# A change to a kernel

A Trainium2 kernel in raw Bass. Each change is traced through the code before it is run; then its result is given, and at the end why.

## The inputs

From the reference program:

~~~python
D_MODEL = 1024
BATCH = 1
SEQ = 256
DEPTH = 2
CTX_LEN = 256
GRID_W = 64
FOURIER_WIDTH = D_MODEL // 4
FOURIER_GROUPS = 4
FOURIER_GROUP_DIM = FOURIER_WIDTH // FOURIER_GROUPS
POOL_WINDOWS = (2, 4, 8, 16)
POOL_WIDTH = D_MODEL // 4
POOL_GROUP_DIM = POOL_WIDTH // len(POOL_WINDOWS)
HEAD_DIM = 64
Q_WIDTH = D_MODEL // 2
N_HEADS = Q_WIDTH // HEAD_DIM
N_KV_HEADS = N_HEADS // 4
GQA_GROUP = N_HEADS // N_KV_HEADS
KV_WIDTH = N_KV_HEADS * HEAD_DIM
ROPE_THETA = 10000.0
ROPE_AX_FREQS = HEAD_DIM // 4
Q_BLOCK = 128
N_BRANCHES = 3
OFF_P = FOURIER_WIDTH
OFF_Q = OFF_P + POOL_WIDTH
OFF_K = OFF_Q + Q_WIDTH
OFF_V = OFF_K + KV_WIDTH
OFF_G = OFF_V + KV_WIDTH
IN_COLS = OFF_G + N_BRANCHES * D_MODEL
PEER_HEADS = 8
PEER_KEYS = 128
PEER_EXPERTS = PEER_KEYS * PEER_KEYS
PEER_TOPK = 16
PEER_KEY_DIM = 128
PEER_QDIM = 2 * PEER_KEY_DIM
PEER_CHUNK = 128
EPS = 1e-6
MIX_WIDTH = 2 * D_MODEL
BLOCK = 128
SWA_HEADS = (MIX_WIDTH // 4) // HEAD_DIM
SWA_WINDOW = 128
def setup_inputs(seed=0):
    out = dict(first_inputs(seed))
    for name, value in second_inputs(seed + 1).items():
        if name != "x":
            out[name + "_2"] = value
    return out
def setup_inputs(seed=0):
    import zlib
    import numpy as np
    out = dict(_drawn_inputs(seed))
    spreads = {}
    factors = {'ctx': 2.732,
     'norm_mix': 4.743,
     'pool_scale': 6.209,
     'q_norm': 8.0,
     'k_norm': 8.0,
     'norm_ffn': 3.415,
     'swa_sinks_2': 8.0,
     'ssm_norm_w_2': 3.658,
     'norm_xq_w_2': 8.0,
     'norm_mem_w_2': 8.0}
    for name, (base, spread) in spreads.items():
        noise = np.random.default_rng([zlib.crc32(name.encode()), seed]).standard_normal(out[name].shape)
        drawn = base * np.exp(spread * noise) if base else spread * noise
        out[name] = jnp.asarray(drawn.astype(out[name].dtype))
    for name, factor in factors.items():
        out[name] = (out[name] * factor).astype(out[name].dtype)
    return out
~~~

## The kernel

This version passes the check below. Parts that the changes do not touch are left out, as marked.

~~~python
from contextlib import ExitStack
from itertools import islice
import numpy as np
import concourse.bass as bass
from concourse import mybir
from concourse.alu_op_type import AluOpType as ALU
ACT = mybir.ActivationFunctionType
F32 = mybir.dt.float32
U32 = mybir.dt.uint32
I32 = mybir.dt.int32
AX = mybir.AxisListType.X
P = 128
DM = 1024
KD = DM // P
# ... lines 15 to 39 left out
class Signal:
    def __init__(self, nc, name):
        self.sem = nc.alloc_semaphore(name)
        self.total = 0
        self.base = 0
        self.watch = None
    def one(self, by=1):
        self.total += by
        return self.sem, by
    def at(self, n):
        if self.watch:
            self.watch(n)
        return self.sem, self.base + n
# ... lines 53 to 72 left out
    ch = np.arange(64)
# ... lines 74 to 77 left out
    inv = (10000.0 ** (-np.arange(16, dtype=np.float32) / 16)).astype(np.float32)
# ... lines 79 to 86 left out
    inv = (1.0 / (10000.0 ** (np.arange(0, 64, 2, dtype=np.float32) / 64))).astype(np.float32)
# ... lines 88 to 90 left out
def build_kernel(nc, io, out):
# ... lines 92 to 96 left out
    turned = area("turned", KD * 512)
# ... lines 98 to 116 left out
    soft = area("soft", 512)
    psum = nc.alloc_psum_tensor("psum", [P, 8, 512], F32)
    ident, ones, iota16 = common[:, 0:128], common[:, 128:256], common[:, 256:272]
    def signal(name):
        return Signal(nc, name)
    products = signal("products")
    read_v, read_a = signal("read_v"), signal("read_a")
    step_v, step_a = signal("step_v"), signal("step_a")
    ready_v, ready_a, ready_g = signal("ready_v"), signal("ready_a"), signal("ready_g")
    filled, emptied = signal("filled"), signal("emptied")
    gated, scaled = signal("gated"), signal("scaled")
# ... lines 128 to 144 left out
    def open_stage():
        for s in every:
            s.base = s.total
    def chain(eng, step, ins):
        ins.then_inc(*step.one())
        eng.wait_ge(*step.now())
# ... lines 151 to 173 left out
        for b, (c0, c1) in enumerate(((0, 512), (512, 1024), (1024, 1280))):
# ... lines 175 to 203 left out
        c0, n = 512 * W2_END, W2_TOKEN_COLS - 512 * W2_END
# ... lines 205 to 207 left out
        for half in range(2):
# ... lines 209 to 315 left out
    def hosted():
        return host[0] and host[0].block
# ... lines 318 to 329 left out
    def run_stage(tensor=None, vector=None, scalar=None, sync=None):
# ... lines 331 to 449 left out
        def vector(dve):
            dve.memset(columns, 0.0).then_inc(*step_v.one())
            dve.wait_ge(*step_v.now())
            for a, rows in enumerate(heights):
                dve.wait_ge(*products.at(a + 1))
                c0 = a * P if a < 2 else 2 * P
                chain(dve, step_v, dve.tensor_copy(columns[:, c0:c0 + rows], psum[:, a, 0:rows]))
            for name in ("conv_w_2", "conv_b_2"):
                c0, n = where[name]
                chain(dve, step_v, dve.tensor_scalar(columns[:, c0:c0 + n], columns[:, c0:c0 + n], HALVED, None, ALU.mult))
# ... lines 460 to 535 left out
        c0 = where["ada_b"][0] + 48 * l
# ... lines 537 to 545 left out
        rows = soft[0:2, 0:512]
# ... lines 547 to 745 left out
        before = read_a.now()
        def tensor(pe):
            if hosted():
                pe.wait_ge(*before)
            for i in range(len(gate_list)):
                if i % 4 == 0:
                    yield 0
                pe.wait_ge(*ready_v.at(i + 1))
                pe.matmul(psum[:, i // 4, 128 * (i % 4):128 * (i % 4) + 128], ones, diag[i % 3],
                          start=True, stop=True).then_inc(*products.one())
        def vector(dve):
            for i, (w, s, k) in enumerate(gate_list):
                if i >= 3:
                    dve.wait_ge(*products.at(i - 2))
                dve.tensor_scalar(diag[i % 3], ident, mods_v[:, 8 * (2 + 3 * w) + k, s:s + 1], None, ALU.mult).then_inc(*ready_v.one())
        def scalar(act):
            for q in range(len(gate_list) // 4):
                act.wait_ge(*products.at(4 * q + 4))
                w, s, k = gate_list[4 * q]
                act.copy(gate_row(w, s)[:, P * k:P * k + 512], psum[:, q, :]).then_inc(*read_a.one())
# ... lines 766 to 771 left out
        def vector(dve):
            dve.wait_ge(sums.summed.sem, ADA_BLOCKS - ADA_FIRST)
            chain(dve, step_v, dve.tensor_tensor(
                out=mods_v[:, 16:48, :], in0=psum[:, 6, 32:96].rearrange("p (j s) -> p j s", s=2),
                in1=ada_bias(0, 16, 48, 2), op=ALU.add))
            gates(dve)
            make_gain(dve, 0, 1, 2)
# ... lines 779 to 788 left out
        chain(dve, step_v, dve.tensor_tensor(out=mods_v[:, j0:j1, 0:1], in0=raw[:, j0:j1, 0:1],
                                             in1=ada_bias(1, j0, j1, 1), op=ALU.add))
    def rest_of_second(sums, j0, j1, count):
        open_stage()
        def vector(dve):
            add_rest_of_second(dve, sums, j0, j1, count)
            make_gain(dve, 1, 1, 1)
        run_stage(vector=vector)
# ... lines 797 to 802 left out
        def vector(dve):
            for j0, j1, ns in ((0, 16, 2), (16, 24, 1)):
                chain(dve, step_v, dve.tensor_copy(mods_v[:, j0:j1, 0:ns], second_mods[:, j0:j1, 0:ns]))
            gates(dve)
            make_gain(dve, 1, 0, 2)
# ... lines 808 to 824 left out
    def norm_stage(tiles, gain, shift, place=None, sync=None):
        open_stage()
        n, nb = len(tiles), banks()
        def scalar(act):
            for i, t in enumerate(tiles):
                act.activation(mixed_v[:, t, :], stream[:, t, :], ACT.Square,
                               accum_out=stats[:, t:t + 1]).then_inc(*ready_a.one())
            for g in range(2 * n) if hosted() else range(1, 2 * n, 2):
                yield g + 1
                act.wait_ge(*products.at(g + 1))
                for q in range(4):
                    k, t = 4 * (g % 2) + q, tiles[g // 2]
                    ins = act.activation(turned_s[t // 2 if place is None else place][:, k, (t % 2) * P:(t % 2) * P + P], psum[:, g % nb, q * P:q * P + P], ACT.Identity,
                                         scale=gain(k, t), bias=shift(k, t) if shift else 0.0)
                ins.then_inc(*read_a.one())
        def vector(dve):
            for i0 in range(0, n, 2):
                t = tiles[i0]
                yield 5.0
                dve.wait_ge(*ready_a.at(i0 + 2))
                inverse_root(dve, stats[:, 16 + t:18 + t], stats[:, t:t + 2], stats[:, 32:38], DM)
                for t in tiles[i0:i0 + 2]:
                    dve.tensor_scalar(mixed_v[:, t, :], stream[:, t, :], stats[:, 16 + t:17 + t], None,
                                      ALU.mult).then_inc(*ready_v.one())
# ... lines 849 to 858 left out
        def tensor(pe):
            for g in range(2 * n):
                t = tiles[g // 2]
                yield g + 1
                pe.wait_ge(*ready_v.at(g // 2 + 1))
                if g >= nb:
                    pe.wait_ge(*(read_v if g % 2 == 0 else read_a).at((g - nb) // 2 + 1))
                for q in range(4):
                    k = 4 * (g % 2) + q
                    mm = pe.transpose(psum[:, g % nb, q * P:q * P + P], mixed_v[:, t, k * P:k * P + P], ident)
                mm.then_inc(*products.one())
# ... lines 870 to 873 left out
        def tensor(pe):
            for g, (sources, _) in enumerate(groups):
                yield g + 1
                if g >= nb and hosted():
                    pe.wait_ge(*read_a.at(g - nb + 1))
                elif g >= nb:
                    pe.wait_ge(*(read_v if g % 2 == 0 else read_a).at((g - nb) // 2 + 1))
                for q, src in enumerate(sources):
                    mm = pe.transpose(psum[:, g % nb, q * P:q * P + P], src, ident)
                mm.then_inc(*products.one())
# ... lines 884 to 898 left out
        def scalar(act):
            for g in range(len(groups)) if hosted() else range(1, len(groups), 2):
                yield g + 1
                act.wait_ge(*products.at(g + 1))
                for c0, w, dst, scale in groups[g][1]:
                    src = psum[:, g % nb, c0:c0 + w]
                    if len(dst.shape) == 3:
                        src = src.rearrange("p (a b) -> p a b", a=dst.shape[1])
                    ins = act.activation(dst, src, ACT.Copy, scale=scale)
                ins.then_inc(*read_a.one())
        run_stage(tensor, vector, scalar, sync)
    class RawTurn:
# ... lines 911 to 914 left out
        def tensor(self, pe):
            for i, (half, t) in enumerate(self.groups):
                for q in range(4):
                    k = 4 * half + q
                    mm = pe.transpose(psum[:, i, q * P:q * P + P], stream[:, t, k * P:k * P + P], ident)
                mm.then_inc(*products.one())
        def await_half(self, pe, half):
# ... lines 922 to 928 left out
        def vector(self, dve):
            for i, (half, t) in enumerate(self.groups[:-1]):
                dve.wait_ge(*products.at(i + 1))
                for q in range(4):
                    k = 4 * half + q
                    ins = dve.tensor_scalar(self.home[:, k, t * P:t * P + P], psum[:, i, q * P:q * P + P],
                                            self.gain(k, t), None, ALU.mult)
                ins.then_inc(*read_v.one())
            dve.wait_ge(*ready_a.at(2))
        def scalar(self, act):
            if len(self.tiles) > 1:
                self.squares(act)
            i, (half, t) = self.count - 1, self.groups[-1]
            act.wait_ge(*products.at(i + 1))
            for q in range(4):
                k = 4 * half + q
                ins = act.activation(self.home[:, k, t * P:t * P + P], psum[:, i, q * P:q * P + P], ACT.Copy, scale=self.gain(k, t))
            ins.then_inc(*read_a.one())
            if len(self.tiles) == 1:
                self.squares(act)
        def squares(self, act):
            for t in range(2):
                act.activation(mixed_v[:, t, :], stream[:, t, :], ACT.Square,
                               accum_out=stats[:, t:t + 1]).then_inc(*ready_a.one())
# ... lines 953 to 955 left out
    def roots_ahead(copies=()):
        def vector(dve):
            inverse_root(dve, roots, stats[:, 0:2], stats[:, 32:38], DM)
            for t in range(2):
                dve.tensor_scalar(roots_diag[:, t, :], ident, roots[:, t:t + 1], None, ALU.mult).then_inc(*ready_v.one())
            dve.wait_ge(*filled.at(1))
            chain(dve, emptied, dve.tensor_copy(roots_row, psum[:, 7, 0:256]))
        def scalar(act):
            act.wait_ge(*ready_v.at(2))
            for dst, src, t in copies:
                act.activation(dst, src, ACT.Copy, scale=roots[:, t:t + 1])
        def tensor(pe):
            pe.wait_ge(*ready_v.at(2))
            for t in range(2):
                mm = pe.matmul(psum[:, 7, t * P:t * P + P], ones, roots_diag[:, t, :], start=True, stop=True)
            mm.then_inc(*filled.one())
        return vector, scalar, tensor
    def linear_stage(jobs, beside=None, sync=None, ahead=None, turn=None):
# ... lines 974 to 976 left out
        for job in jobs:
            keys, kind, items, lhs, dst = job
# ... lines 979 to 981 left out
        order = {"v": turn.count - 1 if turn else 0, "a": 1 if turn else 0}
# ... lines 983 to 989 left out
        def product(g):
            return products.at((turn.count if turn else 0) + after(g) + 1)
        def tensor(pe):
# ... lines 993 to 995 left out
            for job in jobs:
                keys, kind, items, lhs, dst = job
# ... lines 998 to 1008 left out
                for j, w in enumerate(weights):
                    pe.wait_ge(*landing[len(used)])
                    for q, it in enumerate(items):
# ... lines 1012 to 1015 left out
                        if ahead and len(ahead) > 2 and b == 7:
                            pe.wait_ge(*emptied.at(1))
# ... lines 1018 to 1039 left out
        def vector(dve):
# ... lines 1041 to 1047 left out
            for g, (job, it, e) in enumerate(groups):
# ... lines 1049 to 1052 left out
                dve.wait_ge(*product(g))
# ... lines 1054 to 1068 left out
                else:
                    d = dst(it)
                    scale = 1.0
                    if isinstance(d, tuple):
                        d, scale = d
                    if job[1] == "scaled":
                        dve.scalar_tensor_tensor(out=d, in0=psum[:, g % nb, 0:256], scalar=scale, in1=roots_row,
                                                 op0=ALU.mult, op1=ALU.mult).then_inc(*read_v.one())
                        continue
                    dve.tensor_scalar(d, psum[:, g % nb, 0:d.shape[1]], scale, None, ALU.mult).then_inc(*read_v.one())
        def scalar(act):
# ... lines 1080 to 1084 left out
            for g, (job, it, e) in enumerate(groups):
                if e != "a":
                    continue
# ... lines 1088 to 1090 left out
                act.wait_ge(*product(g))
                d = job[4](it)
                scale = 1.0
                if isinstance(d, tuple):
                    d, scale = d
                act.activation(d, psum[:, g % nb, 0:d.shape[1]], ACT.Copy, scale=scale).then_inc(*read_a.one())
            for _ in others:
                pass
        run_stage(tensor, vector, scalar, sync)
# ... lines 1100 to 1103 left out
    sims_area = proj[:, 3072:7168]
    row_slots = ([lent[:, DM * u:DM * u + DM] for u in range(4)]
                 + [turned[:, DM * u:DM * u + DM] for u in range(2)]
# ... lines 1107 to 1110 left out
    four_t, pool_t, attn_t = ([v[:, c0:c1, :] for v in lifted_s] for c0, c1 in ((0, 2), (2, 4), (4, 8)))
# ... lines 1112 to 1114 left out
    def branch_stage(l, s):
        open_stage()
        units = range(2)
        turned_f = mixed[:, 2048 * s:2048 * s + 1024].rearrange("p (u n) -> p u n", u=2)
        pooled = mixed[:, 2048 * s + 1024:2048 * s + 1536].rearrange("p (u n) -> p u n", u=2)
        def tensor(pe):
            for u, ch in enumerate(units):
                yield 2 * u + 1
                for i, table in enumerate((c_len, s_len)):
                    for k in range(2):
# ... lines 1125 to 1133 stand in the diff
                mm.then_inc(*products.one())
            for u, ch in enumerate(units):
                yield 2 * len(units) + 2 * u + 1
                pe.wait_ge(*read_v.at(u + 1))
                pe.matmul(psum[:, 2 * u, 0:256], c_ch, turned_f[:, u, 0:256], start=True, stop=False)
                pe.matmul(psum[:, 2 * u, 0:256], s_ch, turned_f[:, u, 256:512], start=False, stop=True).then_inc(*products.one())
                pe.wait_ge(*read_a.at(u + 1))
                pe.matmul(psum[:, 2 * u + 1, 0:256], pool_blocks[:, (2 * l + ch) * P:(2 * l + ch + 1) * P], pooled[:, u, :],
                          start=True, stop=True).then_inc(*products.one())
        def vector(dve):
            for u in range(len(units)):
                yield 4.0
                dve.wait_ge(*products.at(2 * u + 1))
                dve.tensor_copy(turned_f[:, u, :], psum[:, 2 * u, :]).then_inc(*read_v.one())
            for u, ch in enumerate(units):
                yield 4.0
                dve.wait_ge(*products.at(2 * len(units) + 2 * u + 1))
                dve.tensor_copy(four_t[s][:, ch, :], psum[:, 2 * u, 0:256]).then_inc(*read_v.one())
        def scalar(act):
            for u in range(len(units)):
                yield 2 * u + 2
                act.wait_ge(*products.at(2 * u + 2))
                act.copy(pooled[:, u, :], psum[:, 2 * u + 1, 0:256]).then_inc(*read_a.one())
            for u, ch in enumerate(units):
                yield 2 * len(units) + 2 * u + 2
                act.wait_ge(*products.at(2 * len(units) + 2 * u + 2))
                act.activation(pool_t[s][:, ch, :], psum[:, 2 * u + 1, 0:256], ACT.Copy,
                               scale=column("pool_scale", 2 * l + ch)).then_inc(*read_a.one())
        run_stage(tensor, vector, scalar)
    def rotated(t):
        return sims_area[:, 2816 + 640 * (t % 2):3456 + 640 * (t % 2)]
    def rotate_stage(*args):
        open_stage()
        run_stage(vector=rotate_work(*args))
    def rotate_work(l, tiles, base, cos, sin, axes, gains):
        f = HD // (2 * axes)
        work = ([sims_area[:, 1536 + 640 * i:2176 + 640 * i] for i in range(2)] if gains else
# ... lines 1171 to 1173 left out
        def halves(v):
            return v.rearrange("p (h c d) -> p h c d", h=2, d=HD)
        def vector(dve):
            for t in tiles:
# ... lines 1178 to 1183 left out
                if gains:
                    a = work[0].rearrange("p (h d) -> p h d", d=HD)[:, h0:10, :]
                    chain(dve, step_v, dve.tensor_tensor(out=a, in0=xh, in1=xh, op=ALU.mult))
                    chain(dve, step_v, dve.tensor_reduce(stats[:, h0:10], a, AX, ALU.add))
# ... lines 1188 to 1191 left out
                    if h0 == 0:
                        q = x[:, 0:512]
                        chain(dve, step_v, dve.tensor_tensor(
                            out=q.rearrange("p (h d) -> p h d", d=HD) if t < 2 else paired(dst[:, 0:512]),
                            in0=q.rearrange("p (h d) -> p h d", d=HD) if t < 2 else halves(q),
# ... lines 1197 to 1202 left out
                if t < 2:
                    a, b = work[0], work[1]
                    c, s = cos[:, t, :], sin[:, t, :]
                    chain(dve, step_v, dve.tensor_tensor(out=a.rearrange("p (h d) -> p h d", d=HD), in0=xh,
                                                         in1=c.unsqueeze(1).broadcast_to([P, 10, HD]), op=ALU.mult))
                    xv = x.rearrange("p (h a b f) -> p h a b f", h=10, a=axes, b=2)
                    bv = b.rearrange("p (h a b f) -> p h a b f", h=10, a=axes, b=2)
                    sv = s.rearrange("p (a b f) -> p a b f", a=axes, b=2)
                    for side in range(2):
                        chain(dve, step_v, dve.tensor_tensor(
                            out=bv[:, :, :, side, :], in0=xv[:, :, :, 1 - side, :],
                            in1=sv[:, :, side, :].unsqueeze(1).broadcast_to([P, 10, axes, f]), op=ALU.mult))
                    chain(dve, step_v, dve.tensor_tensor(out=paired(dst[:, 0:512]), in0=halves(a[:, 0:512]),
                                                         in1=halves(b[:, 0:512]), op=ALU.add))
# ... lines 1217 to 1222 stand in the diff
        n = len(units)
        pieces = sum(len(tiles) for _, tiles, _, _ in filler) * KD
        def due(i):
            return pieces * min(i + 1, n) // n
        def fill(pe):
            g = 0
            for key, tiles, lhs, _ in filler:
                w = take(pe, key)
                for t in tiles:
                    if g >= 2:
                        pe.wait_ge(*emptied.at(g - 1))
# ... lines 1234 to 1242 left out
        def empty(act):
            g = 0
            for key, tiles, _, store in filler:
                for t in tiles:
                    act.wait_ge(*filled.at(g + 1))
                    store(act, t, psum[:, 6 + g % 2, :]).then_inc(*emptied.one())
                    g += 1
                    yield
        s_buf, p_buf, t_buf = ([temps[:, w * i:w * i + w] for i in range(i0, i0 + m)]
                               for i0, m, w in ((0, 2, wide), (2, 3, wide), (5, 2, wide)))
# ... lines 1253 to 1260 left out
        def product(j, mk):
            return psum[mk["p0"]:mk["p0"] + mk["np"], deep + 2 + j % 2, mk["c0"]:mk["c0"] + mk["w"]]
        def maxima(i):
            return 1 if i == 0 else 2 * i
        def divided(i):
            return 2 * i + 3 if i < n - 1 else 2 * n
        def tensor(pe):
            filling, done = fill(pe), 0
            for i in range(n + 3):
                if i < n:
                    u = units[i]
                    yield nth_product(i, 0)
                    if i >= deep:
                        pe.wait_ge(*ready_a.at(i - deep + 1))
                    for j, (a, b) in enumerate(u["scores"]):
# ... lines 1276 to 1280 left out
                if 0 <= i - 2 < n:
                    j = i - 2
                    yield nth_product(j, 1)
                    if hosted():
                        pe.wait_ge(*scaled.at(j + 1))
                    else:
                        pe.wait_ge(*ready_v.at(divided(j)))
# ... lines 1288 to 1292 left out
                if i >= 3:
# ... lines 1294 to 1296 left out
                    if j >= 2:
                        pe.wait_ge(*(emptied if hosted() else read_v).at(j - 1))
                    kt = units[j]["keys"] // P
                    for mk in units[j]["outputs"]:
                        o = product(j, mk)
                        for k in range(kt):
                            probs, v = t_buf[j % 2][:, k * P:k * P + P], mk["values"](k)
# ... lines 1304 to 1306 left out
        def vector(dve):
            for i in range(n + 4):
                if i < n:
                    u = units[i]
                    keys = u["keys"]
# ... lines 1312 to 1316 left out
                    if u.get("mask") is not None:
                        dst = s_buf[i % 2][:, 0:keys]
                        if i >= 2:
                            dve.wait_ge(*ready_a.at(i - 1))
# ... lines 1321 to 1326 left out
                    neg = soft[:, 4 * (i % 3):4 * (i % 3) + 1]
                    if u.get("sink") is None:
                        dve.tensor_reduce(neg, src, AX, ALU.max, negate=True).then_inc(*ready_v.one())
                    else:
                        chain(dve, step_v, dve.tensor_reduce(neg, src, AX, ALU.max))
                        dve.tensor_scalar(neg, neg, u["sink"], -1.0, ALU.max, ALU.mult).then_inc(*ready_v.one())
                if 1 <= i <= n:
                    j = i - 1
                    keys = units[j]["keys"]
                    total, extra, inv = (soft[:, 4 * (j % 3) + q:4 * (j % 3) + q + 1] for q in (1, 2, 3))
                    dve.wait_ge(*ready_a.at(j + 1))
                    if units[j].get("sink") is not None:
                        chain(dve, step_v, dve.tensor_tensor(out=total, in0=total, in1=extra, op=ALU.add))
                    if hosted():
                        dve.reciprocal(inv, total).then_inc(*ready_v.one())
                        continue
                    chain(dve, step_v, dve.reciprocal(inv, total))
                    dve.tensor_scalar(p_buf[j % 3][:, 0:keys], p_buf[j % 3][:, 0:keys], inv, None,
                                      ALU.mult).then_inc(*ready_v.one())
# ... lines 1346 to 1349 left out
                        ins = dve.tensor_copy(mk["dst"], product(j, mk))
                    ins.then_inc(*read_v.one())
        def scalar(act):
            emptying, done = empty(act), 0
            for i in range(n + 4 if hosted() else n + 2):
# ... lines 1355 to 1357 left out
                if i < n:
                    u = units[i]
                    keys = u["keys"]
                    yield nth_product(i, 0)
                    act.wait_ge(*ready_v.at(maxima(i)))
                    if i >= 3:
                        act.wait_ge(*products.at(nth_product(i - 3, 1)))
                    neg, total, extra = (soft[:, 4 * (i % 3) + q:4 * (i % 3) + q + 1] for q in range(3))
                    if u.get("sink") is not None:
                        act.activation(extra, u["sink"], ACT.Exp, bias=neg).then_inc(*step_a.one())
                    src = psum[:, i % deep, 0:keys] if u.get("mask") is None else s_buf[i % 2][:, 0:keys]
                    act.activation(p_buf[i % 3][:, 0:keys], src, ACT.Exp, bias=neg, accum_out=total).then_inc(*ready_a.one())
                if hosted() and 1 <= i <= n:
                    j = i - 1
                    probs = p_buf[j % 3][:, 0:units[j]["keys"]]
                    act.wait_ge(*ready_v.at(divided(j)))
                    act.activation(probs, probs, ACT.Copy, scale=soft[:, 4 * (j % 3) + 3:4 * (j % 3) + 4]).then_inc(*scaled.one())
                if 2 <= i < n + 2:
                    j = i - 2
                    keys = units[j]["keys"]
# ... lines 1378 to 1381 left out
                    act.copy(t_buf[j % 2][:, 0:keys], psum[:, deep + j % 2, 0:keys]).then_inc(*read_a.one())
                if hosted() and i >= 4:
# ... lines 1384 to 1388 left out
                    ins.then_inc(*emptied.one())
        run_stage(tensor, vector, scalar, sync)
    def merge_stage(l, s, part="all", place=None, beside=None):
# ... lines 1392 to 1399 left out
        units, gate_at, branch_at = [], [], []
# ... lines 1401 to 1435 left out
        def scalar(act):
            for q, ((_, _, gates, _), _) in enumerate(units):
                if not gates:
                    continue
                yield gate_at[q]
                act.wait_ge(*products.at(gate_at[q]))
                if q >= 2:
                    act.wait_ge(*read_v.at(q - 1))
                act.activation(tanh[q % 2], psum[:, 2 * (q % deep), :], ACT.Tanh, scale=0.5).then_inc(*read_a.one())
# ... lines 1445 to 1592 left out
    def sixteen(dve, searches):
        last = [None] * len(searches)
        for part in range(5):
            for i, (values, indices, src) in enumerate(searches):
                if last[i]:
                    dve.wait_ge(*last[i])
                span = slice(0, 8) if part < 3 else slice(8, 16)
# ... lines 1600 to 1609 left out
        both = search_area(t, l)[:, 0:2 * CANDIDATES].rearrange("p (i n) -> p i n", i=2)
# ... lines 1611 to 1643 left out
        chain(dve, step_v, dve.tensor_tensor(out=first, in0=first, in1=scratch_u, op=ALU.max))
        chain(dve, step_v, dve.tensor_scalar(rough, first, 4.0, None, ALU.mult))
        chain(dve, step_v, dve.scalar_tensor_tensor(out=rough, in0=first, scalar=12.0, in1=rough, op0=ALU.add, op1=ALU.min))
        chain(dve, step_v, dve.scalar_tensor_tensor(out=second, in0=rough, scalar=-4.0, in1=pos, op0=ALU.mult, op1=ALU.add))
    def pair_indices(dve, t, h):
# ... lines 1649 to 1664 left out
        for i in range(2):
            dve.wait_ge(*last[i])
            eq4 = hot[i].rearrange("p (h j r) -> p h j r", h=2, r=16)
            keys = best_i[:, 2 * h:2 * h + 4, :].rearrange("p (h s) k -> p h s k", s=2)[:, :, i, :]
# ... lines 1669 to 1672 left out
    def write_picks(dve, l, t, c0=0, c1=PICKS, written=picked):
        number = spare[:, 2 * TOPK:4 * TOPK] if c1 == 2 * TOPK else side_f[:, c0:c1]
        chain(dve, step_v, dve.scalar_tensor_tensor(out=number, in0=gathered_i[0][:, c0:c1], scalar=128.0,
                                                    in1=gathered_i[1][:, c0:c1], op0=ALU.mult, op1=ALU.add))
# ... lines 1677 to 1681 left out
        def vector(dve):
            pair_indices(dve, t, PEER_HEADS - 2)
            dve.wait_ge(*step_v.now())
            write_picks(dve, l, t, 2 * TOPK, PICKS)
            after(dve)
        run_stage(vector=vector)
# ... lines 1688 to 1690 left out
        run_stage(vector=vector, scalar=scalar)
    def softmax_work(t):
# ... lines 1693 to 1704 left out
        def scalar(act):
            yield None
            act.wait_ge(*ready_v.at(1))
            act.activation(probs_g[:, t, :], top, ACT.Exp).then_inc(*ready_a.one())
        return vector, scalar
    def topk_stage(l, t, beside=None):
# ... lines 1711 to 1715 left out
        def scalar(act):
            if others:
                yield from others(act)
            yield from softmax_scalar(act)
        def step(dve, ins):
            chain(dve, step_v, ins)
        def vector(dve):
# ... lines 1723 to 1732 left out
            for side in range(2):
# ... lines 1734 to 1738 left out
                keys = best_i.rearrange("p (h s) k -> p h s k", s=2)[:, :, side, :]
# ... lines 1740 to 1771 left out
    class RowWork:
# ... lines 1773 to 1814 left out
        def vector_row(self, dve):
# ... lines 1816 to 1831 left out
            if which == 0:
                dve.scalar_tensor_tensor(out=src, in0=src, scalar=1.0, in1=kept_row, op0=ALU.mult, op1=ALU.mult,
                                         accum_out=weight).then_inc(rows_used.sem, 1)
# ... lines 1835 to 1847 left out
        def scalar_rows(self, act, stop):
            while self.row_act < stop:
# ... lines 1850 to 1864 left out
                act.activation(diags[n % DIAGS], ident, ACT.Copy, scale=dots[:, j:j + 1]).then_inc(diag_ready.sem, 1)
# ... lines 1866 to 1887 left out
        def answer(self, act, c0, c1, nth):
            arg, power = (v[:, c0:c1] for v in self.scratch[1:3])
            act.wait_ge(asked.sem, nth)
            act.activation(power, arg, ACT.Exp).then_inc(*answered.one())
        def weigh(self, dve, t, c0, c1, nth):
            power, low, part = (v[:, c0:c1] for v in self.scratch[2:5])
            dots_, probs = dots[:, c0:c1], probs_g[:, t, c0:c1]
# ... lines 1895 to 1924 left out
    def experts_stage(s, gelu_row, guests, sync=None, follows=None):
# ... lines 1926 to 1949 left out
        with nc.Block(no_gpsimd_drain=follows is not None) as block:
# ... lines 1951 to 1966 left out
            def _(sp):
                issue_loads(sp)
                if stored.total:
                    sp.wait_ge(*stored.now())
        rows_used.total += PICKS * 4
        gathers_done[0] += 1
        begun[0] = until_kept
    def turn_heads(s, tiles):
        q_t, k_t = heads[:, 2048:3072].rearrange("p (c t) -> p c t", c=4), heads[:, 3072:3584]
        groups = []
        for t in tiles:
            j = t - 2 * s
            src = rotated(t) if j < 2 else mixed_v[:, t, 0:640]
            if j < 2:
                groups.append(([src[:, c * P:c * P + P] for c in range(4)],
                               [(0, 512, q_t[:, :, j * P:j * P + P], HD ** -0.5)]))
            groups.append(([src[:, 512:640]], [(0, 128, k_t[:, j * P:j * P + P], 1.0)]))
        turn_stage(groups)
    def first_attention(s, sync=None):
        q_t, k_t = heads[:, 2048:3072].rearrange("p (c t) -> p c t", c=4), heads[:, 3072:3584]
        tiles = (2 * s, 2 * s + 1)
        key_tiles = [0, 1, 2, 3] if s == 0 else [2, 3]
        def values(k, half):
# ... lines 1990 to 2007 stand in the diff
        def base(t):
            if s == 0 and t >= 2:
                return context_kv[:, t - 2, 0:128]
            return proj1[:, t % 2, 512:1152]
        return base
    def input_norm(l, tiles, place=None, sync=None):
        norm_stage(tiles, lambda k, t: first_gain(0, k, t // 2), lambda k, t: first_shift(0, k, t // 2), place, sync)
    def project(l, s, with_context, place, sync=None):
        tiles = [2 * s, 2 * s + 1]
        def lhs(k, t):
# ... lines 2018 to 2022 left out
        linear_stage([([("w_in", l, b)], "rows", tiles + [2, 3] if b == 2 and with_context else tiles, lhs,
# ... lines 2024 to 2035 left out
    def mix_early(l):
        def last_of_tables():
            branch_stage(l, 0)
            tables_read.append(products.now())
# ... lines 2040 to 2042 left out
    def mix_late(l):
        return [lambda: input_norm(l, [2, 3]),
                lambda: linear_stage([([("w_in_kv", l)], "rows", [2, 3], normed, lambda t: context_kv[:, t - 2, :])]),
                lambda: rotate_stage(l, [2, 3], attention_base(0), cos1, sin1, 2, True),
                lambda: turn_heads(0, [2, 3]), lambda: first_attention(0, load_second), lambda: merge_stage(l, 0, "late")]
    def to_keys(l, s):
        tiles = [2 * s, 2 * s + 1]
        return [lambda: turn_mixed(s, HALVED),
                lambda: linear_stage([([("w_out", l, b)], "rows", tiles, normed, ("add", lambda t: gate_row(0, s), 512 * b))
# ... lines 2052 to 2054 left out
    def first_block():
# ... lines 2056 to 2068 left out
        turn, out_, norm, back, keys = to_keys(0, 0)
# ... lines 2070 to 2074 left out
        sums.host(keys, 2.0, then_rows=lambda pool: rows_beside_keys(pool, wq0, 4))
# ... lines 2076 to 2081 left out
        wide, slim = (1.2, 0.45), (0.4, 0.4)
# ... lines 2083 to 2094 left out
        turn, out_, norm, back, keys = to_keys(1, 0)
# ... lines 2096 to 2101 left out
        sums.host(keys, 3.4, then_rows=lambda pool: rows_beside_keys(pool, wq0_, 6))
# ... lines 2103 to 2143 left out
    def memory_root():
        def vector(dve):
            dve.wait_ge(*ready_a.at(2))
            inverse_root(dve, stats[:, 18:20], stats[:, 2:4], stats[:, 32:38], DM)
            for t in (2, 3):
                dve.tensor_scalar(mixed_v[:, t, :], stream[:, t, :], stats[:, 16 + t:17 + t], None, ALU.mult).then_inc(*ready_v.one())
        def scalar(act):
            act.wait_ge(*loaded.now())
            for t in (2, 3):
                act.activation(mixed_v[:, t, :], stream[:, t, :], ACT.Square,
                               accum_out=stats[:, t:t + 1]).then_inc(*ready_a.one())
# ... lines 2155 to 2161 left out
    def gain_memory_pair(act, l, g, bank):
        act.wait_ge(*filled.at(g + 1))
        for i in range(2):
            k = 2 * g + i
            ins = act.activation(turned_s[1][:, k, :], psum[:, bank, 256 * i:256 * i + 256], ACT.Copy,
                                 scale=column("norm_mem_w_2", 8 * l + k))
        ins.then_inc(*emptied.one())
    def key_rows(l, scratch, m0):
        rows = scratch.rearrange("p (t n) -> p t n", t=2)
        k_t = memory_k[l].rearrange("p (c t) -> p c t", c=8)
# ... lines 2172 to 2188 left out
        def scalar(act):
            for n in range(4):
# ... lines 2191 to 2193 left out
                act.copy(rows[:, t, 512 * b:512 * b + 512], psum[:, n, :]).then_inc(*read_a.one())
# ... lines 2195 to 2202 left out
        before = read_a.now()
        open_stage()
        tensor_rows, scalar = key_rows(l, gate_rows[:, 0:2048], 1)
        def tensor(pe):
            pe.wait_ge(*before)
            yield from tensor_rows(pe)
        def vector(dve):
            for n in range(8):
                yield 3.5, n + 1
# ... lines 2212 to 2216 left out
    def keys_beside_search(l):
        values_done = read_a.now()
        tensor_rows, scalar_rows = key_rows(l, mixed[:, 2048:4096], 2)
        def tensor(pe):
            yield 1
            pe.wait_ge(*values_done)
            for g in range(4):
                turn_memory_pair(pe, g, g)
            pe.wait_ge(*emptied.at(4))
            yield from tensor_rows(pe)
        def scalar(act):
            yield 1
            for g in range(4):
                gain_memory_pair(act, l, g, g)
            yield from scalar_rows(act)
        return tensor, scalar
    def second_ahead():
# ... lines 2234 to 2238 left out
        def tensor(pe):
# ... lines 2240 to 2247 left out
            for j, b in enumerate(W2_AHEAD):
# ... lines 2249 to 2251 left out
                if j == 0:
                    pe.wait_ge(*emptied.at(2))
# ... lines 2254 to 2256 left out
        def vector(dve):
            yield 3.0, 1
            for j in range(2):
                yield 6.9, 2 + j
        def scalar(act):
            yield 1
            for half in range(2):
                act.wait_ge(*filled.at(half + 1))
# ... lines 2265 to 2267 left out
                ins.then_inc(*emptied.one())
            for j in range(2):
                yield 2 + j
                act.wait_ge(*products.at(j + 1))
                act.copy(mixed_v[:, 3, 512 * j:512 * j + 512], psum[:, 2 + j, :]).then_inc(*read_a.one())
# ... lines 2273 to 2282 left out
    def small_work(l):
# ... lines 2284 to 2291 left out
        def vector(dve, banks, products_before):
            def step(ins):
                chain(dve, step_v, ins)
            dve.wait_ge(*ready_a.at(1))
# ... lines 2296 to 2345 left out
        def scalar(act):
            act.activation(a_row, a_log[l], ACT.Exp).then_inc(*ready_a.one())
            act.wait_ge(*ready_v.at(1))
            act.activation(e, e, ACT.Exp).then_inc(*ready_a.one())
            yield
            for c in range(12):
                act.wait_ge(*ready_v.at(2 + c + 1))
                if c >= 4:
                    act.wait_ge(*read_v.at(c - 3))
                act.activation(tanh[c % 4], conv[:, c, :], ACT.Tanh).then_inc(*ready_a.one())
                yield
        def tensor(pe, banks):
            pe.wait_ge(*ready_v.at(2))
            for bank, src, n in ((banks[0], z[:, :, 0:8], 8), (banks[1], decays, 16)):
                for t in range(2):
                    for k in range(2):
                        pe.matmul(psum[:, bank, n * t:n * t + n], upper[:, k, t * P:t * P + P], src[:, k, :],
                                  start=k == 0, stop=k == 1)
            for bank, src, n in ((banks[0], softened[:, :, 0:8], 8), (banks[1], decays, 16)):
                for k in range(2):
                    mm = pe.matmul(psum[0:n, bank, 256:512], src[:, k, :], upper[:, k, :], start=k == 0, stop=k == 1)
            mm.then_inc(*products.one())
# ... lines 2368 to 2372 left out
    def second_attention(l):
# ... lines 2374 to 2378 left out
        for t in range(2):
            span = slice(t * P, t * P + P)
# ... lines 2381 to 2401 left out
        units = []
        for t in range(2):
            seen = P * (t + 1)
            for half in range(2):
                for c in range(4):
                    rows = slice(64 * half, 64 * half + 64)
# ... lines 2408 to 2429 left out
        temps = turned[:, 2048:3840] if l else turned[:, 0:1792]
# ... lines 2431 to 2442 left out
        order = [(0, 0), (0, 1), (1, 0), (1, 1), (0, 2), (1, 2), (0, 3), (1, 3)]
# ... lines 2444 to 2644 left out
        q_t = lifted[:, 2048:4096].rearrange("p (c t) -> p c t", c=8)
        k_t = (heads[:, 0:2048] if l == 0 else memory_k[1]).rearrange("p (c t) -> p c t", c=8)
# ... lines 2647 to 2659 left out
        units = []
# ... lines 2661 to 2680 left out
        def scalar(act):
            for t in range(2):
                act.activation(mixed_v[:, t, :], stream[:, t, :], ACT.Square,
                               accum_out=stats[:, t:t + 1]).then_inc(*ready_a.one())
        def vector(dve):
            dve.wait_ge(*ready_a.at(2))
            inverse_root(dve, stats[:, 16:18], stats[:, 0:2], stats[:, 32:38], DM)
            dve.wait_ge(*loaded.at(16))
            for t in range(2):
                dve.scalar_tensor_tensor(out=mixed_v[:, t, :], in0=stream[:, t, :], scalar=stats[:, 16 + t:17 + t],
                                         in1=gain, op0=ALU.mult, op1=ALU.mult).then_inc(*ready_v.one())
        run_stage(vector=vector, scalar=scalar, sync=sync)
# ... lines 2693 to 2720 left out
~~~

## The check

Each version is built for the chip and then run in the instruction-level simulator with its race detector on. The run must end, and the outputs must be finite and agree with the reference within bounds. A version can fail by a data race, a semaphore race, a deadlock, NaN or inf, wrong values, a read of memory that it has not written, or a refusal by the build. The simulator fills memory that was never written with NaN and refuses most reads of bytes that still belong to an earlier tile.

## Change 1, to the kernel above

~~~diff
--- before.py
+++ after.py
@@ -1125,9 +1125,9 @@
                         mm = pe.matmul(psum[:, 2 * u, 256 * i:256 * i + 256], proj1[:, k, ch * P:ch * P + P],
                                        table[:, k, :], start=k == 0, stop=k == 1)
                 mm.then_inc(*products.one())
-                for half in range(2):
-                    g = 2 * ch + half
-                    for k in range(2):
+                for k in range(2):
+                    for half in range(2):
+                        g = 2 * ch + half
                         mm = pe.matmul(psum[64 * half:64 * half + 64, 2 * u + 1, 0:256],
                                        proj1[:, k, 256 + 64 * g:320 + 64 * g], pools[:, g, k, :],
                                        start=k == 0, stop=k == 1)
@@ -1217,6 +1217,117 @@
                     chain(dve, step_v, dve.tensor_tensor(out=dst[:, 512:640], in0=a[:, 512:640], in1=b[:, 512:640],
                                                          op=ALU.add))
         return vector
+    def pair_attention(pairs, temps, wide, sync=None):
+        open_stage()
+        n = len(pairs)
+        p_buf, t_buf = ([temps[:, wide * i:wide * i + wide] for i in range(i0, i0 + 4)] for i0 in (0, 4))
+        order = {}
+        for r in range(n + 2):
+            if r < n:
+                order.update({("scores", 2 * r + half): len(order) + 1 + half for half in range(2)})
+            if 1 <= r <= n:
+                order.update({("turned", 2 * r - 2 + half): len(order) + 1 + half for half in range(2)})
+            if r >= 2:
+                order["out", r - 2] = len(order) + 1
+        def product(j):
+            return psum[:, 5, P * (j % 2):P * (j % 2) + P]
+        def maximum(u):
+            return 4 * (u // 2) + u % 2 + 1
+        def divided(u):
+            return 4 * (u // 2) + u % 2 + 3
+        def tensor(pe):
+            for r in range(n + 2):
+                if r < n:
+                    p = pairs[r]
+                    keys = p["keys"]
+                    yield order["scores", 2 * r]
+                    if r:
+                        pe.wait_ge(*ready_a.at(2 * r - 1))
+                    for c0 in (0, keys // 2):
+                        for half, (a, b) in enumerate(p["scores"]):
+                            mm = pe.matmul(psum[:, (2 * r + half) % 3, c0:c0 + keys // 2], a, b[:, c0:c0 + keys // 2], start=True, stop=True)
+                            if c0:
+                                mm.then_inc(*products.one())
+                if 1 <= r <= n:
+                    for u in (2 * r - 2, 2 * r - 1):
+                        yield order["turned", u]
+                        if hosted():
+                            pe.wait_ge(*scaled.at(u + 1))
+                        else:
+                            pe.wait_ge(*ready_v.at(divided(u)))
+                        if u >= 2:
+                            pe.wait_ge(*read_a.at(u - 1))
+                        for k in range(pairs[r - 1]["keys"] // P):
+                            mm = pe.transpose(psum[:, 3 + u % 2, k * P:k * P + P], p_buf[u % 4][:, k * P:k * P + P], ident)
+                        mm.then_inc(*products.one())
+                if r >= 2:
+                    j = r - 2
+                    yield order["out", j]
+                    pe.wait_ge(*read_a.at(2 * j + 2))
+                    if j >= 1:
+                        pe.wait_ge(*(emptied if hosted() else read_v).at(j))
+                    kt = pairs[j]["keys"] // P
+                    for k in range(kt):
+                        for half in range(2):
+                            mm = pe.matmul(product(j)[64 * half:64 * half + 64, :], pairs[j]["values"](k, half),
+                                           t_buf[(2 * j + half) % 4][:, k * P:k * P + P], start=k == 0, stop=k == kt - 1)
+                    mm.then_inc(*products.one())
+        def statistics(u):
+            return (soft[:, 4 * (u % 4) + q:4 * (u % 4) + q + 1] for q in range(3))
+        def vector(dve):
+            for r in range(n + 3):
+                if 1 <= r <= n:
+                    for u in (2 * r - 2, 2 * r - 1):
+                        neg, total, inv = statistics(u)
+                        probs = p_buf[u % 4][:, 0:pairs[r - 1]["keys"]]
+                        dve.wait_ge(*ready_a.at(u + 1))
+                        if hosted():
+                            dve.reciprocal(inv, total).then_inc(*ready_v.one())
+                            continue
+                        chain(dve, step_v, dve.reciprocal(inv, total))
+                        dve.tensor_scalar(probs, probs, inv, None, ALU.mult).then_inc(*ready_v.one())
+                if r >= 3 and not hosted():
+                    dve.wait_ge(*products.at(order["out", r - 3]))
+                    dve.tensor_copy(pairs[r - 3]["dst"], product(r - 3)).then_inc(*read_v.one())
+                if r < n:
+                    for u in (2 * r, 2 * r + 1):
+                        neg, total, inv = statistics(u)
+                        yield 2.0
+                        dve.wait_ge(*products.at(order["scores", u]))
+                        if u >= 4 and hosted():
+                            dve.wait_ge(*scaled.at(u - 3))
+                        dve.tensor_reduce(neg, psum[:, u % 3, 0:pairs[r]["keys"]], AX, ALU.max, negate=True).then_inc(*ready_v.one())
+        def scalar(act):
+            for r in range(n + 3):
+                if hosted() and 1 <= r <= n:
+                    for u in (2 * r - 2, 2 * r - 1):
+                        neg, total, inv = statistics(u)
+                        probs = p_buf[u % 4][:, 0:pairs[r - 1]["keys"]]
+                        act.wait_ge(*ready_v.at(divided(u)))
+                        act.activation(probs, probs, ACT.Copy, scale=inv).then_inc(*scaled.one())
+                if r >= 3 and hosted():
+                    yield order["out", r - 3]
+                    act.wait_ge(*products.at(order["out", r - 3]))
+                    act.copy(pairs[r - 3]["dst"], product(r - 3)).then_inc(*emptied.one())
+                if r < n:
+                    for u in (2 * r, 2 * r + 1):
+                        neg, total, inv = statistics(u)
+                        keys = pairs[r]["keys"]
+                        yield order["scores", u]
+                        act.wait_ge(*ready_v.at(maximum(u)))
+                        if u >= 4:
+                            act.wait_ge(*products.at(order["turned", u - 4]))
+                        act.activation(p_buf[u % 4][:, 0:keys], psum[:, u % 3, 0:keys], ACT.Exp, bias=neg,
+                                       accum_out=total).then_inc(*ready_a.one())
+                if 1 <= r <= n:
+                    for u in (2 * r - 2, 2 * r - 1):
+                        keys = pairs[r - 1]["keys"]
+                        yield order["turned", u]
+                        act.wait_ge(*products.at(order["turned", u]))
+                        if u >= 4:
+                            act.wait_ge(*products.at(order["out", u // 2 - 2]))
+                        act.copy(t_buf[u % 4][:, 0:keys], psum[:, 3 + u % 2, 0:keys]).then_inc(*read_a.one())
+        run_stage(tensor, vector, scalar, sync)
     def attention_stage(units, temps, wide, filler=(), sync=None):
         open_stage()
         deep = 2 if host[0] or filler else 3
@@ -1990,18 +2101,15 @@
             if k < 2:
                 return proj1[:, k, 1152 + 64 * half:1216 + 64 * half]
             return context_kv[:, k - 2, 128 + 64 * half:192 + 64 * half]
-        units = []
+        wide = P * len(key_tiles)
+        pairs = []
         for t in tiles:
-            for half in range(2):
-                for c in range(4):
-                    rows = slice(64 * half, 64 * half + 64)
-                    span = slice((t % 2) * P, (t % 2) * P + P)
-                    units.append(dict(
-                        keys=P * len(key_tiles), scores=[(q_t[rows, c, span], k_t[rows, 0:P * len(key_tiles)])],
-                        outputs=[dict(values=lambda k, half=half: values(k, half), p0=64 * half, np=64, c0=0, w=128,
-                                      turned=True, dst=attn_t[s][rows, c, span])]))
-        wide = P * len(key_tiles)
-        attention_stage(units, sims_area[:, 0:7 * wide], wide, sync=sync)
+            for c in range(4):
+                span = slice((t % 2) * P, (t % 2) * P + P)
+                halves = [slice(64 * half, 64 * half + 64) for half in range(2)]
+                pairs.append(dict(keys=wide, scores=[(q_t[rows, c, span], k_t[rows, 0:wide]) for rows in halves],
+                                  values=values, dst=attn_t[s][:, c, span]))
+        pair_attention(pairs, sims_area[:, 0:8 * wide], wide, sync)
     cos1 = tables[:, 3328:3456].rearrange("p (t d) -> p t d", t=2)
     sin1 = tables[:, 3456:3584].rearrange("p (t d) -> p t d", t=2)
     def attention_base(s):
~~~

### Trace

1. The hunks.
- Hunk 1, `branch_stage.tensor`: swaps the `half` and `k` loops of the pooling matmuls into `psum[64*half:64*half+64, 2*u+1, 0:256]`.
- Hunk 2, new `pair_attention`: scores in PSUM banks 0 to 2, transposes in banks 3 and 4, outputs in bank 5 (two 128-column slots); four `p_buf`, four `t_buf`; statistics in `soft[:, 0:16]`; signals `products`, `ready_a`, `ready_v`, `read_a`, `read_v`, `scaled`, `emptied`, `step_v`.
- Hunk 3, `first_attention`: 8 pairs instead of 16 units; `temps` becomes `sims_area[:, 0:8*wide]`.

2. Hunk 1. Two groups are now open in bank 2u+1 at once. Does the second `start` clear the first group's bits? Half 0 writes partitions 0 to 63, half 1 writes 64 to 127. The Trainium skill, "PSUM — Partial Sum Buffer", states that the first-matmul flag clears bits only on the quadrants written, so groups in different quadrants are independent. The sums survive. The last `mm` (k=1, half=1) still carries the increment. Both matmuls contract over 128 partitions, so they are column tiles of one row group.

3. Hunk 3 space. `sims_area` has 4096 columns and wide is at most 512, so 8*512 = 4096 fits exactly. The range now covers `rotated(t)` (2816 to 4096) in full, where 7*512 stopped at 3584. `rotated` is read by `turn_heads`, an earlier stage. Whether `run_stage` ends in a barrier is left out.

4. Numbering of `products`, n=8. r=0: scores 0, 1 are 1, 2. r=1: scores 2, 3 are 3, 4; turned 0, 1 are 5, 6. r=2: scores 4, 5 are 7, 8; turned 2, 3 are 9, 10; out 0 is 11. The tensor loop increments in that order: for scores at `c0` nonzero, half 0 then half 1.

5. Numbering of `ready_v`. Vector emits max 0, 1 (1, 2), then at r=1 divided 0, 1 (3, 4), max 2, 3 (5, 6). `maximum(2)` = 5, `divided(1)` = 4, `divided(15)` = 28+1+3 = 32, the total. The formulas match.

6. Score banks. Unit u uses bank u % 3, last used by unit u-3. Round r writes units 2r and 2r+1, so it needs the Exp of 2r-3 and 2r-2. `pe.wait_ge(*ready_a.at(2 * r - 1))` covers Exp of units 0 to 2r-2. At r=1: banks 2 and 0, wait 1, Exp 0 done. At r=7: banks 2 and 0, previous users 11 and 12, wait 13. The max reduce of each unit precedes its Exp through `ready_v.at(maximum(u))`, which also keeps VectorE and ScalarE apart in the bank. Unit 2r-1 may still be read, in the third bank. The two halves are row tiles (partitions 0 to 63 and 64 to 127) and go to different banks. Round r's half 1 reuses the bank of round r-1's half 0, already closed by the same wait. The second `start=True` at `c0` clears bits only; the first columns keep their data.

7. Transposes. Bank 3 + u % 2 was last read by the copy of u-2; `read_a.at(u - 1)` covers it, one increment per copy. `p_buf[u % 4]` is ready through `divided(u)` or `scaled.at(u + 1)`. Exp u overwrites `p_buf` of u-4 after `order["turned", u - 4]`.

8. `t_buf`. The copy of u overwrites u-4, read by out (u-4)//2 = u//2-2; the wait names exactly that product. Out j needs copies 2j, 2j+1: `read_a.at(2 * j + 2)`.

9. Bank 5. Out j and the copy of j-1 use other columns of the same bank and quadrants, which would collide. `(emptied if hosted() else read_v).at(j)` waits for copies 0 to j-1, so the bank is free. The halves interleave by quadrant as in step 2. Shapes: `values` is 128 by 64, the moving operand 128 by 128, the output 64 by 128; `dst` takes all 128 partitions, half 0 in rows 0 to 63, as the old `attn_t[s][rows, c, span]`.

10. Deadlock, unhosted. PE round r waits on Exp 2r-2 (needs max 2r-2, needs scores of round r-1). Turned 2r-2 needs divided, emitted at the top of vector round r after Exp 2r-2. Out r-2 needs copy r-3 at vector round r, which waits on out r-3 from PE round r-1. Scalar Exp 2r needs max 2r, after that copy. Scalar round r's copy of u waits on out r-3, earlier. Every wait points backward; last round r=9 out 7 waits `read_v` 7, vector round 9 copies out 6. No cycle.

11. Statistics, unhosted. `neg` of u overwrites u-4, read as bias by Exp u-4; vector already waited on `ready_a.at(u-3)` in an earlier round. `total` of u is written by Exp u; the reciprocal of u-4 read it before max u on VectorE, chained by `step_v`, and Exp u waits on max u. `inv` of u overwrites the scalar read by `tensor_scalar` of u-4. That instruction increments `ready_v`, on which VectorE never waits. An indirect order exists: before reciprocal u VectorE waits on `ready_a.at(u + 1)`, Exp u, which waited on `order["turned", u - 4]`, which waited on `divided(u-4)`. Closed.

12. `neg` against `total` and `inv`. Slots are columns 4(u%4), +1, +2, disjoint, highest column 14 of 512.

13. Statistics, hosted. `inv` of u-4 is read by the scaling on ScalarE; vector waits `scaled.at(u - 3)` before max u, ahead of reciprocal u. The scaling rewrites `probs` after Exp u on the same engine, ordered by `divided(u)`, which follows `ready_a.at(u + 1)`. `total` of u-4 is read by an unchained reciprocal; Exp u waits on `maximum(u)`, a larger `ready_v` count than `divided(u-4)`, so that increment is included.

14. Hosted yields. Scalar round r yields out r-3, scores 2r, 2r+1, turned 2r-2, 2r-1: for r=3 that is 11, 12, 13, 14, 15, ascending. PE yields ascend too. The scaling at the top of scalar round r has no yield, as does the removed stage's. How `run_stage` uses the yields is left out. `open_stage` sets `base` for signals in `every`, also left out. Hosting may restrict banks (`deep = 2 if host[0]`); the old hosted layout used banks 0 to 5, and the new one uses 0 to 5.

15. Removed waits. The old call's waits went with `attention_stage`; the printed ones have counterparts in steps 6 to 9, 11 and 13. Values: no mask or sink was set in the old units, and softmax, scale and key order are unchanged.

16. Weighing. No printed access is left unordered, the counts match, and no cycle forms. The riskiest new access is the three-bank rotation of scores with two units per round, closed by `pe.wait_ge(*ready_a.at(2 * r - 1))`. The remaining doubt lies in the wider `temps` range and the unseen hosting code. The forecast is a pass.

Verdict before the run: it passes the check (chance of passing: 77 in 100).

### Result

The version passed the check. It also gave the right result on a Trainium2 chip.

## Why change 1 passed

A near version failed with a data race:

~~~text
PsumBankConflict: PSUM bank conflict (core 0): PE WRITE(psum) and the earlier DVE READ(psum) both use PSUM bank 5, partitions 0-31, and nothing orders them: the earlier instruction is DVE instruction #232 and engine PE is only synchronized with DVE instructions through #228.
Prior Instruction I-1569 : DVE TensorCopy wait:S[products]>=64 out=[dt.float32@lifted_set+1024:[[4096, 128], [1, 128]]] in=[dt.float32@psum_set+2560:[[4096, 128], [1, 128]]]  update:S[read_v]++1
[cut]
~~~

From that version to this one (the hunks that bear on the fault; 4 others are left out):

~~~diff
--- before.py
+++ after.py
@@ -1265,6 +1265,6 @@
                     yield order["out", j]
                     pe.wait_ge(*read_a.at(2 * j + 2))
-                    if j >= 2:
-                        pe.wait_ge(*(emptied if hosted() else read_v).at(j - 1))
+                    if j >= 1:
+                        pe.wait_ge(*(emptied if hosted() else read_v).at(j))
                     kt = pairs[j]["keys"] // P
                     for k in range(kt):
~~~

The weakest place is bank 5. `product(j)` is `psum[:, 5, P * (j % 2):P * (j % 2) + P]`, so the two output slots are different columns of one bank on all 128 partitions. The Trainium skill, "PSUM — Partial Sum Buffer", states that two engines on one bank and quadrant collide even at different addresses, so alternating slots there gives no double buffering.

The line that keeps it right is `pe.wait_ge(*(emptied if hosted() else read_v).at(j))` under `if j >= 1`: the matmuls of pair j start only after the copies of pairs 0 to j-1 have completed.

The near version waited `.at(j - 1)` under `if j >= 2`, which covers copies 0 to j-2 only and nothing at j = 1. The copy of pair j-1 could then read bank 5 while TensorE wrote pair j. The message fits: a PE write against the DVE TensorCopy I-1569 in bank 5, reading `psum_set+2560`, which is 5 * 512, slot 0, an even pair. The write is cut from the message; it is likely the next, odd pair. Message and skill page agree.

`attention_stage` keeps `.at(j - 1)` under `j >= 2`; it is protected because its `product` alternates banks, `deep + 2 + j % 2`.

The trace in hindsight. Step 9 decided it: it treated the two slots of bank 5 as one resource and found the wait `.at(j)` that frees the bank. 

Steps 3, 14 and 15 rested on left-out lines: the stage boundary in `run_stage`, the use of the yields, the list `every`, and the unprinted waits of `attention_stage`. The simulator pass and the right result on the chip settle the doubts over the wider `temps` range and over hosting, for the calls this kernel makes. Step 16 named the score rotation as riskiest; the near version broke at bank 5 instead.

To carry over. When a change packs alternating matmul outputs into column slots of one PSUM bank, check that the write of item j waits for the evacuation of item j-1, not j-2. A wait carried over from code that alternated banks is one short.
